# A change to a kernel

A Trainium2 kernel in raw Bass. Each change is traced through the code before it is run; then its result is given, and at the end why.

## The inputs

From the reference program:

~~~python
D_MODEL = 1024
BATCH = 1
SEQ = 512
DEPTH = 2
H_A = 8
D_A = 64
H_I = 4
D_I = 64
TOPK_MAX = 256
H_B = 4
D_B = 64
D_FF = 2816
CONV_W = 3
PLE_DIM = 256
ROPE_THETA = 10000.0
Q_BLOCK = 128
EPS = 1e-6
W_A = H_A * D_A
W_B = H_B * 2 * D_B
N_IN = W_A + D_A + D_A + H_I * D_I + D_I + H_I + 2 * (H_B * 2 * D_B) + W_B + 2 * D_MODEL
DEPTH_2 = 1
CHUNK = 64
N_PREV_CHUNKS = 8
BAND = (N_PREV_CHUNKS + 1) * CHUNK
HEAD_DIM = 64
N_HEADS_ATTN = 8
N_HEADS_RWKV = 8
D_ATTN = N_HEADS_ATTN * HEAD_DIM
D_RWKV = N_HEADS_RWKV * HEAD_DIM
REL_CLIP = 128
DECAY_LORA = 64
AAA_LORA = 64
MV_LORA = 32
GATE_LORA = 160
N_GROUPS = 4
EXPERTS_PER_GROUP = 8
N_EXPERTS = N_GROUPS * EXPERTS_PER_GROUP
TOP_K_IN_GROUP = 2
D_EXPERT = 256
D_PLE = 256
DEEPNORM_ALPHA = (2 * DEPTH_2) ** 0.25
DEEPNORM_BETA = (8 * DEPTH_2) ** -0.25
LN_EPS = 1e-5
GN_EPS = 64e-5
NEG_INF = -1e30
Q0 = 0
K0 = D_ATTN
V0 = 2 * D_ATTN
RW0 = 3 * D_ATTN
RW_COLS = 3 * D_RWKV + DECAY_LORA + AAA_LORA + GATE_LORA
def setup_inputs(seed=0):
    out = dict(first_inputs(seed))
    for name, value in second_inputs(seed + 1).items():
        if name != "x":
            out[name + "_2"] = value
    return out
def setup_inputs(seed=0):
    import zlib
    import numpy as np
    out = dict(_drawn_inputs(seed))
    spreads = {}
    factors = {'g_qa': 5.098,
     'g_ka': 5.593,
     'lam_q1': 2.971,
     'lam_k2': 2.721,
     'g_ple_norm': 3.547,
     'rel_bias_2': 44.139,
     'decay_up_2': 6.228,
     'aaa_base_2': 8.0,
     'k_k_2': 200.0,
     'k_a_2': 8.0,
     'r_k_2': 3.493,
     'gn_g_2': 30.923,
     'gn_b_2': 78.153,
     'router_grp_bias_2': 6.672,
     'router_exp_bias_2': 22.042}
    for name, (base, spread) in spreads.items():
        noise = np.random.default_rng([zlib.crc32(name.encode()), seed]).standard_normal(out[name].shape)
        drawn = base * np.exp(spread * noise) if base else spread * noise
        out[name] = __import__('jax').numpy.asarray(drawn.astype(out[name].dtype))
    for name, factor in factors.items():
        out[name] = (out[name] * factor).astype(out[name].dtype)
    return out
~~~

## The kernel

This version passes the check below. Parts that the changes do not touch are left out, as marked.

~~~python
import math
from contextlib import ExitStack
import numpy as np
import concourse.bass as bass
from concourse import mybir
F32 = mybir.dt.float32
F32R = mybir.dt.float32r
ALU = mybir.AluOpType
ACT = mybir.ActivationFunctionType
AX = mybir.AxisListType
T = 512
D = 1024
KT = 8
NEG = -1.0e30
GONE = -3.0e38
EPS = 1e-6
LN_EPS = 1e-5
GN_EPS = 64e-5
# ... lines 19 to 24 stand in the diff
    at = 0
    def put(name, a):
        nonlocal at
        a = np.asarray(a, np.float32).reshape(128, -1)
        parts[name] = (at, at + a.shape[1])
        at += a.shape[1]
        out.append(a)
    p = np.arange(128)
    put("ident", np.eye(128))
    put("ones", np.ones((128, 128)))
    put("blk", (p[:, None] // 64) == (p[None, :] // 64))
    swap = (p // 64) * 64 + (p % 64 + 32) % 64
    put("rot", (p[:, None] == swap[None, :]))
    inv = (np.float32(1) / np.power(np.float32(10000), np.arange(0, 64, 2, dtype=np.float32) / np.float32(64))).astype(np.float32)
    ang = (np.arange(T, dtype=np.float32)[:, None] * inv[None, :]).astype(np.float64).T
    cos, sin = np.cos(ang)[p % 32], np.sin(ang)[p % 32]
    put("cos", cos)
    put("sin", np.where((p % 64 < 32)[:, None], -sin, sin))
    x = np.arange(T)
    put("causal", np.where(x[None, :] - 384 <= p[:, None], 0.0, NEG))
    put("chunk", np.where(p[:, None] < 64, NEG, 0.0) * np.ones((1, 64)))
    s = (p % 64)[:, None]
    t = np.arange(64)[None, :]
    put("eye", s == t)
    put("tri", np.concatenate([s < t, s <= t], axis=1))
# ... lines 50 to 52 left out
    hs = np.zeros((128, 4, 8))
# ... lines 54 to 62 left out
    return np.concatenate(out, axis=1), parts
def small_columns():
    at = 0
    parts = {}
# ... lines 67 to 73 left out
        parts[name] = (at, at + n)
        at += n
    return parts, at
class Queue:
    def __init__(self, engine, sem, name):
        self.engine, self.sem, self.name = engine, sem, name
        self.count = 0
        self.seen = {}
    def w(self, *tickets):
        for t in tickets:
            if t is None:
                continue
            if isinstance(t, list):
                self.w(*t)
                continue
            sem, name, value = t
            if self.seen.get(name, 0) < value:
                self.engine.wait_ge(sem, value)
                self.seen[name] = value
    def inc(self, ins):
        self.count += 1
        ins.then_inc(self.sem, 1)
        return (self.sem, self.name, self.count)
    def last(self):
        return (self.sem, self.name, self.count) if self.count else None
class Slot:
    def __init__(self, ap):
        self.ap = ap
        self.free = []
class Pool:
    def __init__(self, aps):
        self.slots = [Slot(a) for a in aps]
    def get(self):
        assert self.slots, "no slot is free"
        return self.slots.pop(0)
    def put(self, slot, *tickets):
        slot.free = list(tickets)
        self.slots.append(slot)
def program(nc, A, out, sizes, cparts, stop=None, dbg=None):
# ... lines 113 to 115 left out
    with ctx:
        def sb(name, shape, dt=F32):
            return ctx.enter_context(nc.sbuf_tensor(name, shape, dt))
        def sem(name):
            return ctx.enter_context(nc.semaphore(name))
        pe, dve, act, pool, sync = nc.tensor, nc.vector, nc.scalar, nc.gpsimd, nc.sync
        P = Queue(pe, sem("s_pe"), "pe")
        V = Queue(dve, sem("s_dve"), "dve")
        S = Queue(act, sem("s_act"), "act")
        G = Queue(pool, sem("s_pool"), "pool")
        Y = Queue(sync, None, "sync")
        class Dma:
            def __init__(self, name):
                self.sem, self.name, self.n = sem(name), name, 0
            def start(self, queue, dst, src):
                self.n += 16
                queue.engine.dma_start(dst, src).then_inc(self.sem, 16)
                return (self.sem, self.name, self.n)
        hT = sb("hT", [128, KT, T])
        XH = sb("XH", [128, KT, T], F32R)
        XL = sb("XL", [128, KT, T], F32R)
        raw = sb("raw", [128, 2, BLK])
        wh = sb("wh", [128, 3, BLK], F32R)
        wl = sb("wl", [128, 3, BLK], F32R)
        cst = sb("cst", [128, n_const])
        sml = sb("sml", [128, n_small])
        NAR = 15120
        base = (nc.sbuf_base + 31) // 32 * 32
# ... lines 144 to 151 stand in the diff
        def K(name, j=None):
            a, b = sp[name]
            return sml[:, a:b] if j is None else sml[:, a + j:a + j + 1]
        banks = Pool([ctx.enter_context(nc.psum_tensor(f"bank{i}", [128, T], F32))[:, :] for i in range(8)])
        scratch = Pool([scr[:, i, :] for i in range(9)])
        def everything():
            return [P.last(), V.last(), S.last(), G.last()]
        d_c, d_s, d_x = Dma("d_c"), Dma("d_s"), Dma("d_x")
        t_c = d_c.start(Y, cst[:, :], A["consts"])
        t_s = d_s.start(Y, sml[:, :], A["small"])
        t_x = d_x.start(Y, hT[:, :, :], A["xT"])
        for q in (P, V, S, G):
            q.w(t_c, t_s, t_x)
        d_raw = [Dma(f"d_raw{i}") for i in range(2)]
        class Stream:
            def __init__(self):
                self.loaded = 0
                self.split = 0
                self.used = 0
                self.raw_t = []
                self.split_t = []
                self.done = {}
            def load(self):
                n = self.loaded
                if n >= len(sizes):
                    return
                if n >= 2:
                    Y.w(*self.split_t[n - 2])
                k = sizes[n]
                self.raw_t.append(d_raw[n % 2].start(Y, raw[:, n % 2, 0:k], A["W"][n, :, 0:k]))
                self.loaded += 1
            def cut(self):
                n = self.split
                if n >= len(sizes):
                    return
                k = sizes[n]
                r, h, l = raw[:, n % 2, 0:k], wh[:, n % 3, 0:k], wl[:, n % 3, 0:k]
                if n >= 3:
                    S.w(self.done[n - 3])
                    V.w(self.done[n - 3])
                S.w(self.raw_t[n])
                th = S.inc(act.activation(h, r, ACT.Copy))
                V.w(th, self.raw_t[n])
                tl = V.inc(dve.tensor_tensor(l, r, h.bitcast(F32), ALU.subtract))
                self.split_t.append((th, tl))
                self.split += 1
                self.load()
            def next(self, n_cols):
                n = self.used
                self.used += 1
                while self.split <= n:
                    self.cut()
                P.w(*self.split_t[n])
                k = sizes[n]
                return [x[:, n % 3, 0:k].rearrange("p (k n) -> p k n", n=n_cols) for x in (wh, wl)]
            def finished(self, ticket):
                self.done[self.used - 1] = ticket
                while self.split < self.used + 2:
                    if self.split >= len(sizes) or (self.split >= 3 and self.split - 3 not in self.done):
                        break
                    self.cut()
        stream = Stream()
        for _ in range(2):
# ... lines 215 to 235 left out
        def products(ps, w, x, ks, c0, c1, first, last):
            h, l = w
            n = len(ks)
            for i, (k, xh, xl) in enumerate(ks):
# ... lines 240 to 242 left out
                mm = pe.matmul(ps, l[:, k, c0:c1], xh, start=False, stop=z)
            return P.inc(mm)
        def linear(n_cols, ks, evac, step=3):
            w = stream.next(n_cols)
            got = []
            for i in range((n_cols + 127) // 128):
                m = min(128, n_cols - 128 * i)
                b = banks.get()
                P.w(*b.free)
                t = products(b.ap[0:m, :], w, None, ks, 128 * i, 128 * i + m, True, True)
                got.append((b, t))
            stream.finished(t)
            for i, (b, t) in enumerate(got):
                evac(i, b, t)
            settle(3)
            background(step)
        def natural(n_cols, evac):
            h, l = stream.next(n_cols)
            got = []
            for ti in range(4):
# ... lines 263 to 265 left out
                for k in range(KT):
                    pe.matmul(b.ap[:, 0:n_cols], XH[:, k, tt], h[:, k, :], start=k == 0, stop=False)
                    pe.matmul(b.ap[:, 0:n_cols], XL[:, k, tt], h[:, k, :], start=False, stop=False)
                    mm = pe.matmul(b.ap[:, 0:n_cols], XH[:, k, tt], l[:, k, :], start=False, stop=k == KT - 1)
# ... lines 270 to 275 left out
        xk = [(k, XH[:, k, :], XL[:, k, :]) for k in range(KT)]
# ... lines 277 to 293 left out
        def total(acc, t_acc, ones="ones"):
# ... lines 295 to 299 left out
        def inverse_root(b, t, scale, eps):
# ... lines 301 to 305 left out
            t2 = S.inc(act.activation(r.ap, r.ap, ACT.Sqrt))
# ... lines 307 to 309 left out
        def split_x(dh, dl, src, *tickets):
            S.w(*tickets)
            th = S.inc(act.activation(dh, src, ACT.Copy))
            V.w(th, *tickets)
            return V.inc(dve.tensor_tensor(dl, src, dh.bitcast(F32), ALU.subtract))
# ... lines 315 to 330 left out
        def layer_norm(g, b_, j, split=True):
# ... lines 332 to 347 left out
            for k in range(KT):
                V.w(t)
                t1 = V.inc(dve.scalar_tensor_tensor(out=hT[:, k, :], in0=hT[:, k, :], scalar=K(g, j + k), in1=r.ap,
# ... lines 351 to 359 left out
        def rope(dst, t_dst, scale=None):
# ... lines 361 to 365 left out
            t1 = V.inc(dve.tensor_tensor(u.ap, b.ap, C("sin"), ALU.mult))
            banks.put(b, t1)
            G.w(t_dst, t)
            t2 = G.inc(pool.tensor_tensor(dst, dst, C("cos"), ALU.mult))
# ... lines 370 to 372 left out
            if scale is not None:
                sb_, ts = scale
# ... lines 375 to 378 left out
        class HeadNorm:
            def __init__(self, n):
                self.n = n
                self.b = banks.get()
                P.w(*self.b.free)
                self.tiles = []
            def add(self, dst, gain, b, t):
# ... lines 386 to 388 left out
                ts = S.inc(act.activation(s.ap, b.ap, ACT.Square))
# ... lines 390 to 393 left out
                a, _ = cparts["hsel"]
# ... lines 395 to 398 left out
            def close(self, put):
# ... lines 400 to 405 left out
                t2 = S.inc(act.activation(r.ap[0:n, :], r.ap[0:n, :], ACT.Sqrt))
# ... lines 407 to 409 left out
                a, _ = cparts["hbr"]
# ... lines 411 to 421 left out
        cols = [0]
# ... lines 423 to 425 left out
        def probs(q, k, mask, n, scale, tq, got):
# ... lines 427 to 435 left out
            t2 = V.inc(dve.tensor_scalar(tz(c + 1), tz(c), -1.0, None, ALU.mult))
# ... lines 437 to 444 left out
        def turned(s, t, ti, got):
# ... lines 446 to 448 left out
            for j in range(ti + 1):
                mm = pe.transpose(b.ap[:, 128 * j:128 * j + 128], s.ap[:, 128 * j:128 * j + 128], C("ident"))
# ... lines 451 to 460 left out
        def attend(q, k, v, mask, ti, tq, acc, out_ap, first, finish):
            n = 128 * (ti + 1)
            got = []
# ... lines 464 to 472 left out
            for j in range(ti + 1):
                mm = pe.matmul(out_ap(acc[0]), v(j), o.ap[:, 128 * j:128 * j + 128], start=j == 0, stop=j == ti)
# ... lines 475 to 479 left out
        def A_(off, n):
            return ar[:, off:off + n]
        def A3(off, k, n=T):
            return ar[:, off:off + k * n].rearrange("p (k n) -> p k n", n=n)
        def evac_add(n0):
            def f(i, b, t):
                V.w(t)
                banks.put(b, V.inc(dve.tensor_tensor(hT[:, n0 + i, :], b.ap, hT[:, n0 + i, :], ALU.add)))
            return f
# ... lines 489 to 493 left out
        def gated_branches(XA, XB, t_in, c0):
# ... lines 495 to 497 left out
            for j in range(4):
                sg = {}
                def gate(which):
                    def f(i, b, t):
                        s = scratch.get()
                        S.w(t, *s.free)
                        ts = S.inc(act.activation(s.ap, b.ap, ACT.Sigmoid))
# ... lines 505 to 511 left out
                done = []
# ... lines 513 to 520 left out
                for i, which, b, t in done:
                    s, ts = sg[which, i]
# ... lines 523 to 528 left out
                    else:
                        t1 = V.inc(dve.tensor_tensor(s.ap, b.ap, s.ap, ALU.mult))
                        banks.put(b, t1)
                        V.w(t0, t1)
                        t2 = V.inc(dve.tensor_tensor(o, o, s.ap, ALU.add))
# ... lines 534 to 539 left out
        def first_layer(li):
# ... lines 541 to 550 left out
            QB, KB, VB = take(2048), take(2048), take(2048)
# ... lines 552 to 770 left out
            for c in FCH:
# ... lines 772 to 776 left out
                for j in range(0, c, 2):
                    conv = {}
                    def evac_conv(which, j=j):
                        def f(i, b, t):
# ... lines 781 to 786 left out
                            t1 = V.inc(dve.scalar_tensor_tensor(out=s.ap[:, 1:T], in0=b.ap[:, 0:T - 1],
# ... lines 788 to 831 left out
            for j in range(4):
                def f(i, b, t, j=j):
# ... lines 834 to 838 left out
                    t1 = V.inc(dve.tensor_tensor(s.ap, s.ap, pp[:, 2 * j + i, :], ALU.mult))
                    V.w(t1)
                    t1 = V.inc(dve.tensor_tensor(hT[:, 2 * j + i, :], hT[:, 2 * j + i, :], s.ap, ALU.add))
# ... lines 842 to 863 left out
        def bc(ap, shape):
            return ap.to_broadcast(shape)
# ... lines 866 to 869 left out
        fence = everything()
# ... lines 871 to 903 left out
        last = {}
# ... lines 905 to 912 left out
        def out_of(h):
            r0 = 64 * (h % 2)
            return lambda b: b.ap[r0:r0 + 64, 128 * (h // 2):128 * (h // 2) + 128]
        jobs = []
        for ti in range(4):
            n = 128 * (ti + 1)
            acc = []
            for h in range(8):
                r0 = 64 * (h % 2)
# ... lines 922 to 929 left out
        fence = everything()
# ... lines 931 to 938 left out
        def mixed(dst, b, t, col, rows=128):
# ... lines 940 to 942 left out
            t1 = V.inc(dve.scalar_tensor_tensor(out=dst[:, 1:T], in0=b.ap[0:rows, 0:T - 1], scalar=K("mu", col)[0:rows, :],
# ... lines 944 to 965 left out
        LR, MK = ar[:, 10752:11776], ar[:, 11776:12800]
        X, XT, T1, Lm = (A_(12800 + 512 * i, 512) for i in range(4))
# ... lines 968 to 977 left out
        for j in range(4):
# ... lines 979 to 1002 left out
            t, src = t_lw, lw
# ... lines 1004 to 1006 left out
            for n_, sh in enumerate((1, 2, 4, 8, 16, 32)):
# ... lines 1008 to 1010 left out
                t1 = V.inc(dve.tensor_tensor(c8(dst)[:, :, sh:64], c8(src)[:, :, sh:64], c8(src)[:, :, 0:64 - sh], ALU.add))
                t2 = S.inc(act.activation(c8(dst)[:, :, 0:sh], c8(src)[:, :, 0:sh], ACT.Copy))
                V.w(t2)
                S.w(t1)
                t, src = [t1, t2], dst
# ... lines 1016 to 1018 left out
            tk = V.inc(dve.tensor_scalar(kkT, kT, K("kk", j), None, ALU.mult))
            s = scratch.get()
            S.w(tk, *s.free)
            ts = S.inc(act.activation(s.ap, kkT, ACT.Square))
# ... lines 1023 to 1078 left out
            for src, dst in ((aT, Bn), (kT, Kn), (vT, Vn)):
                b = banks.get()
                P.w(*b.free)
                for i in range(4):
                    mm = pe.transpose(b.ap[:, 128 * i:128 * i + 128], src[:, 128 * i:128 * i + 128], C("ident"))
# ... lines 1084 to 1090 left out
            for lhs, dst in ((Bz, LR), (Kz, MK)):
                for half in range(2):
                    b = banks.get()
                    P.w(*b.free)
                    for c in range(4 * half, 4 * half + 4):
                        for h in range(2):
                            pr = 64 * (c % 2)
                            col = 128 * (2 * (c // 2 - 2 * half) + h)
                            mm = pe.matmul(b.ap[pr:pr + 64, col:col + 128], lhs[h][:, 64 * c:64 * c + 64],
# ... lines 1100 to 1107 left out
            for c in range(8):
                for h in range(2):
                    pr = 64 * (c % 2)
                    col = 64 * (2 * (c // 2) + h)
                    mm = pe.matmul(b.ap[pr:pr + 64, col:col + 64], AR4[:, c, 0, :],
# ... lines 1113 to 1126 left out
            def small(lhs, rhs):
                b = banks.get()
                P.w(*b.free)
                for c in range(8):
                    for h in range(2):
                        pr = 64 * (c % 2)
                        col = 64 * (2 * (c // 2) + h)
                        mm = pe.matmul(b.ap[pr:pr + 64, col:col + 64], lhs[pr:pr + 64, col:col + 64],
# ... lines 1135 to 1137 left out
            for m in (2, 4, 8, 16, 32):
# ... lines 1139 to 1146 left out
                if m < 32:
                    b1, u1 = small(XT, T1)
                b2, t = small(T1, XT)
# ... lines 1150 to 1158 left out
            gu = scratch.get()
            V.w(*gu.free)
            t_S = None
            for c in range(8):
# ... lines 1163 to 1170 left out
                for h in range(2):
                    hr = 64 * h
                    col = 128 * (2 * cp + h)
                    mm = pe.matmul(o[:, hr:hr + 64], MK[pr:pr + 64, col:col + 64],
# ... lines 1175 to 1180 left out
                for h in range(2):
                    col = 64 * (2 * cp + h)
                    mm = pe.matmul(b.ap[pr:pr + 64, 128 + 64 * h:192 + 64 * h], XT[pr:pr + 64, col:col + 64],
# ... lines 1184 to 1196 left out
                for h in range(2):
# ... lines 1198 to 1202 left out
                    mm = pe.matmul(o, v_[:, hr:hr + 64], MK[pr:pr + 64, col + 64:col + 128], start=False, stop=True,
# ... lines 1204 to 1229 left out
            ts = S.inc(act.activation(s.ap, YT, ACT.Square))
# ... lines 1231 to 1254 left out
        fence = everything()
        for q in (V, S):
            q.w(*fence)
        XA = [arr_r[:, o:o + 2048].rearrange("p (k n) -> p k n", n=T) for o in (4096, 6144)]
        XB = [arr_r[:, o:o + 2048].rearrange("p (k n) -> p k n", n=T) for o in (8192, 10240)]
        t1 = split_x(XA[0], XA[1], ya)
        t2 = split_x(XB[0], XB[1], yr)
        gated_branches(XA, XB, [t1, t2], 0)
        def evac_alpha(n0):
            def f(i, b, t):
                V.w(t)
                banks.put(b, V.inc(dve.scalar_tensor_tensor(out=hT[:, n0 + i, :], in0=hT[:, n0 + i, :], scalar=ALPHA,
                                                            in1=b.ap, op0=ALU.mult, op1=ALU.add)))
            return f
        for j in range(4):
            linear(256, xk, evac_alpha(2 * j))
        t = layer_norm("lng", "lnb", 0)
        if stop == "ln3":
            dump(hT[:, :, :])
            return
        fence = everything()
        for q in (V, S, P):
            q.w(*fence)
        RO = ar[:, 14000:15100]
        def R(a, n, *dims):
            v = RO[:, a:a + n]
# ... lines 1281 to 1286 stand in the diff
        P.w(*b.free)
        for ti in range(4):
            for k in range(KT):
# ... lines 1290 to 1295 stand in the diff
        vv(dve.tensor_tensor(lg, b.ap[:, 0:144].rearrange("p (x y) -> p x y", x=4),
                             bc(K("rbias").unsqueeze(1), [128, 4, 36]), ALU.add))
        banks.put(b, V.last())
        gl, el = lg[:, :, 0:4], lg[:, :, 4:36]
        gm, gs = R(144, 4), R(148, 4)
        gd, oh, eq = R(152, 16, 4, 4), R(168, 16, 4, 4), R(184, 16, 4, 4)
        mx = R(200, 4)
        m1, m2, w1, w2_, dd = R(204, 4), R(208, 4), R(212, 4), R(216, 4), R(220, 4)
        me, oa, ob, qq = R(224, 128, 4, 32), R(352, 128, 4, 32), R(480, 128, 4, 32), R(608, 128, 4, 32)
        comb = R(736, 128, 4, 32)
        def w4(v, n):
            return bc(v.unsqueeze(2), [128, 4, n])
        vv(dve.tensor_reduce(gm, gl, AX.X, ALU.max))
        vv(dve.tensor_tensor(gd, gl, w4(gm, 4), ALU.subtract))
        vv(dve.tensor_scalar(oh, gd, 0.0, None, ALU.is_equal))
        S.w(V.last())
        V.w(S.inc(act.activation(gd, gd, ACT.Exp)))
        vv(dve.tensor_reduce(gs, gd, AX.X, ALU.add))
        vv(dve.reciprocal(gs, gs))
        vv(dve.tensor_tensor(eq, oh, bc(C("gidx").unsqueeze(1), [128, 4, 4]), ALU.mult))
        vv(dve.tensor_reduce(mx, eq, AX.X, ALU.max))
        vv(dve.tensor_tensor(oh, eq, w4(mx, 4), ALU.is_equal))
        vv(dve.tensor_scalar(oh, oh, -1.0, 1.0e30, ALU.add, ALU.mult))
        for g in range(4):
            vv(dve.tensor_tensor(me[:, :, 8 * g:8 * g + 8], el[:, :, 8 * g:8 * g + 8],
                                 w4(oh[:, :, g], 8), ALU.add))
        def first_of(dst, v, m):
            vv(dve.tensor_reduce(m, v, AX.X, ALU.max))
            vv(dve.tensor_tensor(qq, v, w4(m, 32), ALU.is_equal))
            vv(dve.tensor_tensor(qq, qq, bc(C("eidx").unsqueeze(1), [128, 4, 32]), ALU.mult))
            vv(dve.tensor_reduce(mx, qq, AX.X, ALU.max))
            vv(dve.tensor_tensor(dst, qq, w4(mx, 32), ALU.is_equal))
        first_of(oa, me, m1)
        vv(dve.scalar_tensor_tensor(out=me, in0=oa, scalar=-2.0e30, in1=me, op0=ALU.mult, op1=ALU.add))
        first_of(ob, me, m2)
        vv(dve.tensor_tensor(dd, m2, m1, ALU.subtract))
        S.w(V.last())
        V.w(S.inc(act.activation(dd, dd, ACT.Exp)))
        vv(dve.tensor_scalar(w1, dd, 1.0, None, ALU.add))
# ... lines 1335 to 1393 stand in the diff
            return
        fence = everything()
        for q in (V, S, Y):
            q.w(*fence)
        pt = A3(0, 2)
        ph = arr_r[:, 1024:2048].rearrange("p (k n) -> p k n", n=T)
        pl = arr_r[:, 2048:3072].rearrange("p (k n) -> p k n", n=T)
        pp = A3(4096, 8)
        t = d_p.start(Y, pt, A["pT"][2])
        for k in range(2):
            t1 = split_x(ph[:, k, :], pl[:, k, :], pt[:, k, :], t)
        P.w(t1)
        embed(ph, pl, pp)
        for j in range(4):
            def f_e(i, b, t, j=j):
                s = scratch.get()
                S.w(t, *s.free)
                ts = S.inc(act.activation(s.ap, b.ap, ACT.Sigmoid))
                banks.put(b, ts)
                V.w(ts)
                t1 = V.inc(dve.tensor_tensor(s.ap, s.ap, pp[:, 2 * j + i, :], ALU.mult))
                V.w(t1)
                t1 = V.inc(dve.scalar_tensor_tensor(out=hT[:, 2 * j + i, :], in0=hT[:, 2 * j + i, :], scalar=ALPHA,
                                                    in1=s.ap, op0=ALU.mult, op1=ALU.add))
                scratch.put(s, t1)
            linear(256, xk, f_e)
# ... lines 1420 to 1423 left out
def weight_blocks(W):
    blocks = []
    def cols(w, idx, k0=0, k1=None):
        w = w[128 * k0:(128 * k1 if k1 else None)]
        k = w.shape[0] // 128
        return w.reshape(k, 128, w.shape[1])[:, :, idx].transpose(1, 0, 2).reshape(128, -1)
    r = np.arange
    for i in range(2):
# ... lines 1432 to 1439 left out
        for j in range(4):
            s = r(256 * j, 256 * j + 256)
            blocks += [cols(w, 2500 + s), cols(w, 3524 + s)]
            blocks.append(np.concatenate([cols(W["w_branch_a"][i], s), cols(W["w_branch_b"][i], s)], axis=1))
        for j in range(4):
            blocks.append(cols(W["w_out"][i], r(256 * j, 256 * j + 256)))
        f0 = 0
        for c in FCH:
            for j in range(0, c, 2):
                s = r(128 * (f0 + j), 128 * (f0 + j) + 256)
                blocks += [cols(W["w_up"][i], s), cols(W["w_up"][i], 2816 + s)]
            for j in range(4):
                blocks.append(cols(W["w_down"][i], r(256 * j, 256 * j + 256), f0, f0 + c))
            f0 += c
        blocks.append(cols(W["w_ple_proj"][i], r(1024)))
        for j in range(4):
            blocks.append(cols(W["w_ple_gate"][i], r(256 * j, 256 * j + 256)))
    w = W["w_in_2"][0]
    for c in (r(0, 512), r(512, 1024), r(1024, 1536)):
        blocks += [cols(w, c[:256]), cols(w, c[256:])]
    RW = 1536
    blocks.append(cols(w, r(RW + 1536, RW + 1792)))
    blocks.append(cols(w, r(RW + 1792, RW + 1824)))
    for j in range(4):
        s = r(RW + 128 * j, RW + 128 * j + 128)
        blocks += [cols(w, np.concatenate([s, 512 + s])), cols(w, 1024 + s)]
    for j in range(4):
        s = r(256 * j, 256 * j + 256)
        blocks += [cols(w, 3360 + s), cols(w, 4384 + s)]
# ... lines 1469 to 1484 stand in the diff
    W = {k: np.asarray(v) for k, v in inp.items()}
    consts, cparts = const_table()
    parts, n_small = small_columns()
    small = np.zeros((128, n_small), np.float32)
    def put(name, a):
        x, y = parts[name]
        small[:, x:y] = a
    def twice(v):
        return np.concatenate([v, v])[:, None]
    for i in range(2):
        put(f"gmix{i}", columns(W["g_mix_norm"][i]))
        for n, s in (("gqa", "g_qa"), ("gka", "g_ka"), ("gqb", "g_qb"), ("gkb", "g_kb")):
            put(f"{n}{i}", twice(W[s][i]))
        put(f"gsub{i}", W["g_subln"][i][:, None])
        a, _ = parts[f"lam{i}"]
        for j, s in enumerate(("lam_q1", "lam_k1", "lam_q2", "lam_k2")):
# ... lines 1501 to 1504 left out
        put(f"cb{i}", columns(W["conv_b"][i]))
# ... lines 1506 to 1508 left out
    a, _ = parts["mu"]
# ... lines 1510 to 1517 left out
    put("lnb", columns(W["ln_b_2"][0].reshape(-1)))
    put("rbias", np.concatenate([W["router_grp_bias_2"][0], W["router_exp_bias_2"][0]])[None, :])
    wr = np.concatenate([W["router_grp_2"][0], W["router_exp_2"][0]], axis=1)
    put("wrt", wr.reshape(8, 128, 36).transpose(1, 0, 2).reshape(128, -1))
    lora = np.zeros((4, 128, 384), np.float32)
    for j in range(4):
        c = slice(128 * j, 128 * j + 128)
        lora[j, 0:64, 0:128] = W["decay_up_2"][0][:, c]
        lora[j, 64:128, 0:128] = W["aaa_up_2"][0][:, c]
        lora[j, :, 128:256] = W["gate_up_2"][0][0:128, c]
        lora[j, 0:32, 256:384] = W["gate_up_2"][0][128:160, c]
    dist = 384 + np.arange(128)[:, None] - np.arange(512)[None, :]
    bias = W["rel_bias_2"][:, np.clip(dist, -128, 128) + 128]
    p_all = np.concatenate([W["p"][:, 0], W["p_2"][:, 0]])
    tiles = {
        "lora": lora,
        "bias": np.ascontiguousarray(bias.transpose(1, 0, 2).reshape(128, -1)),
        "consts": consts,
        "small": small,
        "xT": np.ascontiguousarray(W["x"][0].T.reshape(8, 128, 512).transpose(1, 0, 2)),
        "pT": np.ascontiguousarray(p_all.transpose(0, 2, 1).reshape(3, 2, 128, 512).transpose(0, 2, 1, 3)),
    }
    blocks = weight_blocks(W)
    sizes = [b.shape[1] for b in blocks]
    big = np.zeros((len(blocks), 128, BLK), np.float32)
# ... lines 1543 to 1548 stand in the diff
    from concourse.bass_utils import run_bass_kernel_spmd as _run
    tiles, sizes, cparts = lay_out(inputs)
    nc = _bacc.Bacc("TRN2", target_bir_lowering=False, num_devices=1)
    arrays, args = {}, {}
    for name, a in tiles.items():
        arrays[f"in_{name}"] = a
        args[name] = nc.dram_tensor(f"in_{name}", a.shape, mybir.dt.from_np(a.dtype), kind="ExternalInput").ap()
    out = nc.dram_tensor("out_y", (128, 8, 512), F32, kind="ExternalOutput").ap()
    program(nc, args, out, sizes, cparts)
    r = _run(nc, [arrays], core_ids=[0])
    y = np.asarray(r.results[0]["out_y"])
    return y.transpose(1, 0, 2).reshape(1024, 512).T.reshape(1, 512, 1024)
~~~

## The check

Each version is built for the chip and then run in the instruction-level simulator with its race detector on. The run must end, and the outputs must be finite and agree with the reference within bounds. A version can fail by a data race, a semaphore race, a deadlock, NaN or inf, wrong values, a read of memory that it has not written, or a refusal by the build. The simulator fills memory that was never written with NaN and refuses most reads of bytes that still belong to an earlier tile.

## Change 1, to the kernel above

~~~diff
--- before.py
+++ after.py
@@ -19,6 +19,9 @@
 ALPHA = 2.0 ** 0.25
 BLK = 2048
 FCH = [8, 8, 6]
+NT = 39
+MOEC = 13624
+POOL_CUTS = (2, 5)
 def const_table():
     parts = {}
     out = []
@@ -144,8 +147,13 @@
         ar = sb("arena", [128, NAR])
         rounded = nc.alloc_sbuf_tensor_at("arena_rounded", [128, NAR], F32R, offset=base)
         arr_r = rounded[:, :]
+        slots = sb("slots", [128, 2, NT], mybir.dt.int32)
+        owner = sb("owner", [1, 128], mybir.dt.int32)
+        xtok = nc.dram_tensor("xtok", (T, D), F32, kind="Internal").ap()
+        ytok = nc.dram_tensor("ytok", (2 * T, D), F32, kind="Internal").ap()
         scr = sb("scr", [128, 9, T])
         tiny = sb("tiny", [128, 256])
+        weight = tiny[:, 0:8]
         def C(name):
             a, b = cparts[name]
             return cst[:, a:b]
@@ -1281,6 +1289,9 @@
             if len(dims) == 2:
                 return v.rearrange("p (x y) -> p x y", x=dims[0])
             return v
+        d_m = Dma("d_m")
+        Y.w(*fence)
+        t_cm = d_m.start(Y, A_(MOEC, A["moec"].shape[1]), A["moec"])
         lg = R(0, 144, 4, 36)
         wrt = K("wrt").rearrange("p (k n) -> p k n", n=36)
         b = banks.get()
@@ -1290,6 +1301,21 @@
                 mm = pe.matmul(b.ap[:, 36 * ti:36 * ti + 36], hT[:, k, 128 * ti:128 * ti + 128], wrt[:, k, :],
                                start=k == 0, stop=k == KT - 1)
         t = P.inc(mm)
+        xn = A3(8192, 4, 1024)
+        d_t = Dma("d_t")
+        for ti in range(4):
+            for half in range(2):
+                b1 = banks.get()
+                P.w(*b1.free)
+                for k in range(4):
+                    mm = pe.transpose(b1.ap[:, 128 * k:128 * k + 128],
+                                      hT[:, 4 * half + k, 128 * ti:128 * ti + 128], C("ident"))
+                t1 = P.inc(mm)
+                S.w(t1)
+                t1 = S.inc(act.activation(xn[:, ti, 512 * half:512 * half + 512], b1.ap, ACT.Copy))
+                banks.put(b1, t1)
+            Y.w(t1)
+            t_tok = d_t.start(Y, xtok[128 * ti:128 * ti + 128, :], xn[:, ti, :])
         def vv(ins):
             V.w(V.inc(ins))
         V.w(t)
@@ -1335,59 +1361,271 @@
         vv(dve.reciprocal(w1, w1))
         vv(dve.tensor_tensor(w1, w1, gs, ALU.mult))
         vv(dve.tensor_tensor(w2_, w1, dd, ALU.mult))
-        vv(dve.tensor_tensor(oa, oa, w4(w1, 32), ALU.mult))
-        vv(dve.tensor_tensor(ob, ob, w4(w2_, 32), ALU.mult))
-        vv(dve.tensor_tensor(comb, oa, ob, ALU.add))
+        cm = A_(MOEC, A["moec"].shape[1])
+        V.w(t_cm)
+        P.w(t_cm)
+        before, count_to = cm[:, 0:128], cm[:, 128:256]
+        tile_to, pair, upto, part = cm[:, 256:256 + NT], cm[:, 256 + NT:264 + NT], cm[0:32, 264 + NT:328 + NT], \
+            cm[:, 328 + NT:329 + NT]
+        onehot_p, onehot_t = A3(12288, 8, 128), A3(12288 + 1024, 8, NT)
+        oab, rank, owned, basis = qq, R(480, 128, 4, 32), R(736, 8), R(744, 64)
+        prod = R(808, 128, 4, 32)
+        place, tile_, over = R(936, 8), R(944, 8), R(952, 8)
+        fidx, gidx_ = R(960, NT), R(1000, NT)
+        vv(dve.tensor_copy(weight[:, 0:4], w1))
+        vv(dve.tensor_copy(weight[:, 4:8], w2_))
+        vv(dve.tensor_tensor(oab, oa, ob, ALU.add))
+        b, b2 = banks.get(), banks.get()
+        P.w(*b.free, *b2.free, V.last())
+        for ti in range(4):
+            for tj in range(ti):
+                pe.matmul(b.ap[:, 32 * ti:32 * ti + 32], C("ones"), oab[:, tj, :], start=tj == 0, stop=False)
+            mm = pe.matmul(b.ap[:, 32 * ti:32 * ti + 32], before, oab[:, ti, :], start=ti == 0, stop=True)
+        t = P.inc(mm)
+        for ti in range(4):
+            mm = pe.matmul(b2.ap[0:32, 0:1], oab[:, ti, :], C("ones")[:, 0:1], start=ti == 0, stop=ti == 3)
+        t2 = P.inc(mm)
+        V.w(t2)
+        vv(dve.tensor_scalar(owned[0:32, 0:1], b2.ap[0:32, 0:1], 0.0, None, ALU.is_gt))
+        for j in (1, 2, 3):
+            vv(dve.scalar_tensor_tensor(out=owned[0:32, 0:1], in0=b2.ap[0:32, 0:1], scalar=128.0 * j,
+                                        in1=owned[0:32, 0:1], op0=ALU.is_gt, op1=ALU.add))
+        banks.put(b2, V.last())
+        b2 = banks.get()
+        P.w(*b2.free, V.last())
+        t2 = P.inc(pe.matmul(b2.ap[:, 0:64], owned[0:32, 0:1].to_broadcast([32, 128]), upto, start=True, stop=True))
+        V.w(t)
+        vv(dve.tensor_copy(rank, b.ap[:, 0:128].rearrange("p (x y) -> p x y", x=4)))
+        banks.put(b, V.last())
+        V.w(t2)
+        vv(dve.tensor_copy(basis, b2.ap[:, 0:64]))
+        banks.put(b2, V.last())
+        vv(dve.tensor_scalar(prod[:, 0, :], basis[:, 32:64], part, None, ALU.is_le))
+        vv(dve.tensor_reduce(owned[:, 1:2], prod[:, 0, :], AX.X, ALU.add))
+        vv(dve.tensor_scalar(owned[:, 1:2], owned[:, 1:2], 31.0, None, ALU.min))
         b = banks.get()
         P.w(*b.free, V.last())
-        for ti in range(4):
-            mm = pe.transpose(b.ap[0:32, 128 * ti:128 * ti + 128], comb[:, ti, :], C("ident"))
-        t = P.inc(mm)
-        cT = ar[0:32, 13000:13512]
-        S.w(t)
-        t = S.inc(act.activation(cT, b.ap[0:32, :], ACT.Copy))
-        banks.put(b, t)
-        P.w(t)
-        for k in range(KT):
-            t = V.inc(dve.tensor_scalar(hT[:, k, :], hT[:, k, :], ALPHA, None, ALU.mult))
-        V.w(t)
-        uh = arr_r[:, 0:4096].rearrange("p (k n) -> p k n", n=T)
-        ul = arr_r[:, 4096:8192].rearrange("p (k n) -> p k n", n=T)
-        for g4 in range(8):
-            fence = [P.last()]
-            S.w(*fence)
-            V.w(*fence)
-            for e4 in range(4):
-                e = 4 * g4 + e4
-                cb = scratch.get()
+        t_own = P.inc(pe.matmul(b.ap[0:1, 0:128], owned[:, 1:2], C("ident"), start=True, stop=True))
+        V.w(t_own)
+        vv(dve.tensor_copy(owner[0:1, :], b.ap[0:1, 0:128]))
+        banks.put(b, V.last())
+        Y.w(V.last())
+        for c_, one in ((0, oa), (1, ob)):
+            vv(dve.tensor_tensor(prod, one, rank, ALU.mult))
+            vv(dve.tensor_reduce(place[:, 4 * c_:4 * c_ + 4], prod, AX.X, ALU.add))
+            vv(dve.tensor_tensor(prod, one, bc(basis[:, 0:32].unsqueeze(1), [128, 4, 32]), ALU.mult))
+            vv(dve.tensor_reduce(tile_[:, 4 * c_:4 * c_ + 4], prod, AX.X, ALU.add))
+        vv(dve.tensor_scalar(over, place, 128.0, None, ALU.is_ge))
+        for j in (2, 3):
+            vv(dve.scalar_tensor_tensor(out=over, in0=place, scalar=128.0 * j, in1=over, op0=ALU.is_ge, op1=ALU.add))
+        vv(dve.tensor_tensor(tile_, tile_, over, ALU.add))
+        vv(dve.scalar_tensor_tensor(out=place, in0=over, scalar=-128.0, in1=place, op0=ALU.mult, op1=ALU.add))
+        for x in range(8):
+            V.inc(dve.tensor_scalar(onehot_p[:, x, :], count_to, place[:, x:x + 1], None, ALU.is_equal))
+            t = V.inc(dve.tensor_scalar(onehot_t[:, x, :], tile_to, tile_[:, x:x + 1], pair[:, x:x + 1],
+                                        ALU.is_equal, ALU.mult))
+        b = banks.get()
+        P.w(*b.free, t)
+        for x in range(8):
+            mm = pe.matmul(b.ap[:, 0:NT], onehot_p[:, x, :], onehot_t[:, x, :], start=x == 0, stop=x == 7)
+        V.w(P.inc(mm))
+        vv(dve.tensor_scalar(fidx, b.ap[:, 0:NT], 4096.0, None, ALU.add))
+        banks.put(b, V.last())
+        vv(dve.tensor_copy(slots[:, 1, :], fidx))
+        vv(dve.tensor_scalar(gidx_, fidx, 512.0, -512.0, ALU.is_ge, ALU.mult))
+        vv(dve.tensor_tensor(gidx_, gidx_, fidx, ALU.add))
+        vv(dve.tensor_copy(slots[:, 0, :], gidx_))
+        assert len(scratch.slots) == 9
+        fence = everything() + [t_tok]
+        for q in (V, S, P, G, Y):
+            q.w(*fence)
+        flat = "p a b -> p (a b)"
+        xe = [scr[:, 2 * i:2 * i + 2, :].rearrange(flat) for i in range(3)]
+        act_ = [scr[:, 6 + i, 0:256] for i in range(2)]
+        ye = [A_(8192 + 1024 * i, 1024) for i in range(2)]
+        xs = [[arr_r[:, 10240 + 2048 * w_ + 1024 * i:11264 + 2048 * w_ + 1024 * i].rearrange("p (k n) -> p k n", n=128)
+               for w_ in range(2)] for i in range(2)]
+        hs = [arr_r[:, 14336 + 256 * w_:14592 + 256 * w_].rearrange("p (k n) -> p k n", n=128) for w_ in range(2)]
+        for i in range(3):
+            t = V.inc(dve.memset(xe[i], 0.0))
+        G.w(t)
+        order = []
+        for i in range(NT):
+            order += [(i, 0), (i, 1)] + ([(i - 1, 2)] if i else [])
+        order.append((NT - 1, 2))
+        d_e = [Dma(f"d_e{i}") for i in range(4)]
+        class Experts:
+            def __init__(self):
+                self.loaded = self.split = self.used = 0
+                self.raw_t, self.split_t, self.done = [], [], []
+                for _ in range(4):
+                    self.load()
+            def load(self):
+                n = self.loaded
+                if n >= len(order):
+                    return
+                if n >= 4:
+                    Y.w(*self.split_t[2 * (n - 4)], *self.split_t[2 * (n - 4) + 1])
+                i, part_ = order[n]
+                e = nc.values_load(owner[0:1, i:i + 1], engines=[mybir.EngineType.SP], min_val=0, max_val=31)
+                src = A["WE"][bass.ds(e, 1), part_, :, :].rearrange("o p n -> p (o n)")
+                self.raw_t.append(d_e[n % 4].start(Y, A_(2048 * (n % 4), 2048), src))
+                self.loaded += 1
+            def cut(self):
+                n = self.split
+                if n >= 2 * len(order):
+                    return
+                r = A_(2048 * (n // 2 % 4) + 1024 * (n % 2), 1024)
+                s_ = n % 4
+                h, l = (x[:, 2 * s_:2 * s_ + 2, :].rearrange(flat) for x in (XH, XL))
+                free = self.done[n - 4] if n >= 4 else None
+                Q, eng = (G, pool) if n % 6 in POOL_CUTS else (V, dve)
+                S.w(free, self.raw_t[n // 2])
+                th = S.inc(act.activation(h, r, ACT.Copy))
+                Q.w(free, th, self.raw_t[n // 2])
+                tl = Q.inc(eng.tensor_tensor(l, r, h.bitcast(F32), ALU.subtract))
+                self.split_t.append((th, tl))
+                self.split += 1
+                if n % 2:
+                    self.load()
+            def next(self, n_cols):
+                n = self.used
+                self.used += 1
+                while self.split <= n:
+                    self.cut()
+                P.w(*self.split_t[n])
+                s_ = n % 4
+                return [x[:, 2 * s_:2 * s_ + 2, :].rearrange(flat).rearrange("p (k n) -> p k n", n=n_cols)
+                        for x in (XH, XL)]
+            def finished(self, ticket):
+                self.done.append(ticket)
+                while self.split < min(self.used + 3, 2 * len(order)):
+                    self.cut()
+        experts = Experts()
+        d_g = [Dma(f"d_g{i}") for i in range(3)]
+        d_y = [Dma(f"d_y{i}") for i in range(2)]
+        t_gather, t_scatter, turned_t, xs_t, xs_read = {}, {}, {}, {}, {}
+        def gather(i):
+            if i >= NT:
+                return
+            G.w(turned_t.get(i - 3))
+            d = d_g[i % 3]
+            d.n += 16
+            pool.indirect_dma_start(xe[i % 3], None, xtok, bass.IndirectOffsetOnAxis(ap=slots[:, 0, i:i + 1], axis=0),
+                                    bounds_check=T - 1, oob_is_err=False).then_inc(d.sem, 16)
+            t_gather[i] = (d.sem, d.name, d.n)
+        def tokens(i):
+            if i >= NT:
+                return
+            P.w(t_gather[i])
+            two = []
+            for half in range(2):
                 b = banks.get()
                 P.w(*b.free)
-                t = P.inc(pe.matmul(b.ap, C("ident")[0:32, e:e + 1].to_broadcast([32, 128]), cT, start=True, stop=True))
-                S.w(t, *cb.free)
-                t_cb = S.inc(act.activation(cb.ap, b.ap, ACT.Copy))
-                banks.put(b, t_cb)
-                sg = {}
-                def f_gate(i, b, t):
-                    s = scratch.get()
-                    S.w(t, *s.free)
-                    ts = S.inc(act.activation(s.ap, b.ap, ACT.Silu))
-                    banks.put(b, ts)
-                    V.w(ts, t_cb)
-                    sg[i] = (s, V.inc(dve.tensor_tensor(s.ap, s.ap, cb.ap, ALU.mult)))
-                def f_up(i, b, t):
-                    s, ts = sg[i]
-                    V.w(t, ts)
-                    t1 = V.inc(dve.tensor_tensor(s.ap, b.ap, s.ap, ALU.mult))
-                    banks.put(b, t1)
-                    sg["t"] = split_x(uh[:, 2 * e4 + i, :], ul[:, 2 * e4 + i, :], s.ap, t1)
-                    scratch.put(s, sg["t"])
-                linear(256, xk, f_gate)
-                linear(256, xk, f_up)
-                scratch.put(cb, sg["t"])
-            P.w(sg["t"])
-            ku = [(k, uh[:, k, :], ul[:, k, :]) for k in range(8)]
-            for j in range(4):
-                linear(256, ku, evac_add(2 * j))
+                for k in range(4):
+                    kk = 4 * half + k
+                    mm = pe.transpose(b.ap[:, 128 * k:128 * k + 128], xe[i % 3][:, 128 * kk:128 * kk + 128], C("ident"))
+                two.append((b, P.inc(mm)))
+            turned_t[i] = two[1][1]
+            for half, (b, t) in enumerate(two):
+                src = b.ap.rearrange("p (k n) -> p k n", n=128)
+                kk = slice(4 * half, 4 * half + 4)
+                xs_t[i] = split_x(xs[i % 2][0][:, kk, :], xs[i % 2][1][:, kk, :], src, t, xs_read.get(i - 2))
+                banks.put(b, xs_t[i])
+            gather(i + 3)
+        def hidden(i):
+            b = banks.get()
+            P.w(*b.free, xs_t[i])
+            xh, xl = xs[i % 2]
+            for q in range(4):
+                h, l = experts.next(512)
+                for kk in range(2):
+                    k = 2 * q + kk
+                    pe.matmul(b.ap, xh[:, k, :], h[:, kk, :], start=k == 0, stop=False)
+                    pe.matmul(b.ap, xl[:, k, :], h[:, kk, :], start=False, stop=False)
+                    mm = pe.matmul(b.ap, xh[:, k, :], l[:, kk, :], start=False, stop=k == 7)
+                t = P.inc(mm)
+                experts.finished(t)
+            xs_read[i] = t
+            s = act_[i % 2]
+            S.w(t, hid_t.get(i - 2))
+            ts = S.inc(act.activation(s, b.ap[:, 0:256], ACT.Silu))
+            V.w(ts)
+            t1 = V.inc(dve.tensor_tensor(s, s, b.ap[:, 256:512], ALU.mult))
+            banks.put(b, t1)
+            return s, t1
+        hid_t = {}
+        def turn_hidden(i, s, t1):
+            b = banks.get()
+            P.w(*b.free, t1)
+            for k in range(2):
+                mm = pe.transpose(b.ap[:, 128 * k:128 * k + 128], s[:, 128 * k:128 * k + 128], C("ident"))
+            hid_t[i] = P.inc(mm)
+            hid_t["x"] = split_x(hs[0], hs[1], b.ap[:, 0:256].rearrange("p (k n) -> p k n", n=128), hid_t[i])
+            banks.put(b, hid_t["x"])
+        def down(i):
+            two = [banks.get(), banks.get()]
+            P.w(*two[0].free, *two[1].free, hid_t["x"])
+            for kt in range(2):
+                h, l = experts.next(512)
+                for half in range(2):
+                    o = two[half].ap
+                    pe.matmul(o, hs[0][:, kt, :], h[:, half, :], start=kt == 0, stop=False)
+                    pe.matmul(o, hs[1][:, kt, :], h[:, half, :], start=False, stop=False)
+                    mm = pe.matmul(o, hs[0][:, kt, :], l[:, half, :], start=False, stop=kt == 1)
+                t = P.inc(mm)
+                experts.finished(t)
+            y_ = ye[i % 2]
+            S.w(t, t_scatter.get(i - 2))
+            ta = S.inc(act.activation(y_[:, 0:512], two[0].ap, ACT.Copy))
+            banks.put(two[0], ta)
+            V.w(t, t_scatter.get(i - 2))
+            tb = V.inc(dve.tensor_copy(y_[:, 512:1024], two[1].ap))
+            banks.put(two[1], tb)
+            G.w(ta, tb)
+            d = d_y[i % 2]
+            d.n += 16
+            pool.indirect_dma_start(ytok, bass.IndirectOffsetOnAxis(ap=slots[:, 1, i:i + 1], axis=0), y_, None,
+                                    bounds_check=2 * T - 1, oob_is_err=False).then_inc(d.sem, 16)
+            t_scatter[i] = (d.sem, d.name, d.n)
+        for i in range(3):
+            gather(i)
+        tokens(0)
+        for i in range(NT):
+            s, t1 = hidden(i)
+            tokens(i + 1)
+            if i:
+                down(i - 1)
+            turn_hidden(i, s, t1)
+        down(NT - 1)
+        fence = everything() + [t_scatter[NT - 1], t_scatter[NT - 2]]
+        for q in (V, S, P, G, Y):
+            q.w(*fence)
+        y2 = [A3(4096 * c_, 4, 1024) for c_ in range(2)]
+        d_r = [Dma(f"d_r{i}") for i in range(4)]
+        got = []
+        for ti in range(4):
+            for c_ in range(2):
+                r0 = T * c_ + 128 * ti
+                t = d_r[ti].start(Y, y2[c_][:, ti, :], ytok[r0:r0 + 128, :])
+            got.append(t)
+        eight = [banks.get() for _ in range(8)]
+        for b in eight:
+            P.w(*b.free)
+        for ti in range(4):
+            S.w(got[ti])
+            t = S.inc(act.activation(y2[0][:, ti, :], y2[0][:, ti, :], ACT.Copy, scale=weight[:, ti:ti + 1]))
+            V.w(t, got[ti])
+            t = V.inc(dve.scalar_tensor_tensor(out=y2[0][:, ti, :], in0=y2[1][:, ti, :], scalar=weight[:, 4 + ti:5 + ti],
+                                               in1=y2[0][:, ti, :], op0=ALU.mult, op1=ALU.add))
+            P.w(t)
+            for k in range(KT):
+                t = P.inc(pe.transpose(eight[k].ap[:, 128 * ti:128 * ti + 128],
+                                       y2[0][:, ti, 128 * k:128 * k + 128], C("ident")))
+                if ti == 3:
+                    V.w(t)
+                    banks.put(eight[k], V.inc(dve.scalar_tensor_tensor(
+                        out=hT[:, k, :], in0=hT[:, k, :], scalar=ALPHA, in1=eight[k].ap, op0=ALU.mult, op1=ALU.add)))
         layer_norm("lng", "lnb", 8)
         if stop == "ln4":
             dump(hT[:, :, :])
@@ -1469,16 +1707,25 @@
         blocks.append(np.concatenate([cols(W["w_branch_attn_2"][0], s), cols(W["w_branch_rwkv_2"][0], s)], axis=1))
     for j in range(4):
         blocks.append(cols(W["w_out_2"][0], r(256 * j, 256 * j + 256)))
-    for g4 in range(8):
-        for e in range(4 * g4, 4 * g4 + 4):
-            blocks += [cols(W["exp_gate_2"][0, e], r(256)), cols(W["exp_up_2"][0, e], r(256))]
-        down = W["exp_down_2"][0, 4 * g4:4 * g4 + 4].reshape(1024, 1024)
-        for j in range(4):
-            blocks.append(cols(down, r(256 * j, 256 * j + 256)))
     blocks.append(cols(W["ple_proj_2"][0], r(1024)))
     for j in range(4):
         blocks.append(cols(W["ple_gate_2"][0], r(256 * j, 256 * j + 256)))
     return blocks
+def expert_weights(W):
+    gu = np.concatenate([W["exp_gate_2"][0], W["exp_up_2"][0]], axis=2)
+    gu = gu.reshape(32, 2, 4, 128, 512).transpose(0, 1, 3, 2, 4).reshape(32, 2, 128, BLK)
+    dn = W["exp_down_2"][0].reshape(32, 2, 128, 1024).transpose(0, 2, 1, 3).reshape(32, 1, 128, BLK)
+    return np.ascontiguousarray(np.concatenate([gu, dn], axis=1))
+def slot_consts():
+    p = np.arange(128)[:, None]
+    x = np.arange(8)[None, :]
+    upto = np.zeros((128, 64))
+    e = np.arange(32)
+    upto[0:32, 0:32] = e[:, None] < e[None, :]
+    upto[0:32, 32:64] = e[:, None] <= e[None, :]
+    parts = [p < np.arange(128)[None, :], np.arange(128)[None, :] + 0 * p, np.arange(NT)[None, :] + 0 * p,
+             128 * x + p - 4096, upto, p]
+    return np.concatenate([np.asarray(a, np.float32) for a in parts], axis=1)
 def columns(v):
     return np.asarray(v).reshape(-1, 128).T
 def lay_out(inp):
@@ -1543,6 +1790,8 @@
     for i, b in enumerate(blocks):
         big[i, :, :b.shape[1]] = b
     tiles["W"] = big
+    tiles["WE"] = expert_weights(W)
+    tiles["moec"] = slot_consts()
     return tiles, sizes, cparts
 def kernel(**inputs):
     import concourse.bacc as _bacc
~~~

### Trace

1. Diff in order.
   - Hunk 1: constants NT=39, MOEC=13624, POOL_CUTS.
   - Hunk 2: SBUF `slots` and `owner` (312 and 512 B), DRAM `xtok` (512 rows) and `ytok` (1024 rows), and `weight` as a view of `tiny`.
   - Hunk 3: loads `moec` into the arena on `d_m`.
   - Hunk 4: transposes hT into `xn`, then stores it to `xtok` on `d_t`.
   - Hunk 5: replaces the dense experts with slot computation, gather, expert loop, scatter and recombination.
   - Hunks 6 and 7: host weights `WE` and constants `moec`.

2. Space. The two sizes sum to 824 B. The widths of `cst` and `sml` are partly left out, so no total can be formed. `slots` comes after `arena_rounded`, so the alias offset is unaffected.

3. Does `moec` fit? Its width is 128+128+39+8+64+1 = 368, and 13624+368 = 13992, below 14000 where RO starts. The cuts are `tile_to` 256:295, `pair` 295:303, `upto` 303:367 and `part` 367:368, in the order of `parts` in `slot_consts`. `xn` spans 8192 to 12288, `onehot_p` 12288 to 13312, and `onehot_t` 13312 to 13624. They touch without overlapping. V and P wait on `t_cm` before use.

4. Token store. Each ACT copy waits on `t1` from PE, and ACT is in order, so `Y.w(t1)` after the second half covers both halves. The four stores share `d_t`, and only the final value 64 is awaited. That needs all four complete, as the Trainium skill's DMA page requires of a full count. `t_tok` sits in the fence before any gather.

5. Is NT enough? There are 1024 pairs over 32 experts, so the sum of ceil(n/128) is at most 32 + 992/128, which rounds down to 39. It is enough.

6. PSUM groups in the rank matmul. For ti=0 only `before` runs, with start True. For ti=3 there are three `ones` matmuls, the first with start, then `before` with stop. Each group finishes before the next start clears the bank's bits, so no partial sum is lost. `b2` accumulates four matmuls into 32 partitions. That agrees with the PSUM page of the Trainium skill.

7. Do the small R regions overlap anything live? The printed base layout is `me, oa, ob, qq = R(224..), R(352..), R(480..), R(608..)`. The new line reads `oab, rank, owned, basis = qq, R(480, 128, 4, 32), R(736, 8), R(744, 64)`. `oab` takes 608 to 736; `qq` is dead there. `owned`, `basis`, `prod` (808 to 936), `place`, `tile_`, `over`, `fidx` (960 to 999) and `gidx_` (1000 to 1039) are disjoint. `rank` at 480 to 608 is exactly `ob`.

8. Is `ob` dead by then? Its order of use is:
   - `vv(dve.tensor_tensor(oab, oa, ob, ALU.add))` reads it.
   - `vv(dve.tensor_copy(rank, b.ap[:, 0:128]...))` overwrites it.
   - `for c_, one in ((0, oa), (1, ob))` reads it again.
   So the second trip has `one` equal to `rank`. `prod` is rank squared, and `place[:, 4:8]` is the sum of squares over 32 experts. `tile_[:, 4:8]` is the sum of rank times basis. Nothing rewrites the one-hot between. The accesses are all in DVE order with waits, so this is no race, only bad data.

9. Following the numbers. For c_=0 the slots are correct. For c_=1, take token 300. Its ranks over 32 experts sum to 600, mean near 19 for even routing, so the sum of squares is above 11000. `over` reaches at most 3, and place stays above 10000, so it matches no column of `count_to`. Its tile sum also passes 38. `onehot_p` for that token is all zero, so no slot holds its second pair. A real second-choice slot therefore reads 0, `fidx` becomes 4096, and `gidx_` becomes 4096-512 = 3584. Both exceed T-1 and 2T-1, so the gather and the scatter skip it with `oob_is_err=False`.

10. Token 0. Its rank row is all zero, giving place 0, tile 0. If that slot holds a first choice of value v, the sum is (v-4096)+(512-4096), and adding 4096 gives v-3584, a negative index. Its treatment by the indirect DMA is not stated in the Trainium skill. Only a few early tokens can fall this way.

11. Who writes `ytok` rows 512 to 1023? Only scatters whose index is 512 or more, meaning x of 4 to 7. By step 9 nearly all of those are missing, so most of these rows are never written. The recombination still loads `ytok[r0:r0+128]` with r0 = 512+128*ti into `y2[1]`. DVE then reads it in `in0=y2[1][:, ti, :], scalar=weight[:, 4 + ti:5 + ti]`. Memory never written holds NaN, so `y2[0]`, the transposes and hT become NaN in those token columns. The final output carries it.

12. Remaining synchronisation.
    - Gather i waits on `turned_t[i-3]`, and tokens(i) waits on the gather's full count.
    - Scatter i reuses `ye[i%2]` only after `t_scatter[i-2]`, awaited by ACT and DVE.
    - Expert load n=4 waits on splits 0 and 1. Cut n=4 waits on `done[0]`.
    - XH and XL use slot n%4, two rows each, which is eight rows.
    - The closing fence waits on the last scatter of each of two semaphores, whose earlier ones were already awaited.
    - `owner` is written by DVE and `Y.w(V.last())` precedes the register loads.
    - `min(…, 31)` keeps unused tiles in range.

13. GpSimd legality. Its added operands are `r`, `h`, `l`, `xe`, `y_` and `slots` in SBUF, and `xtok` and `ytok` in DRAM. PSUM is read only by ACT and DVE. For the `eight` banks, all eight are back in the pool after `down(NT-1)`.

14. Weighing. The overwrite of `ob` by `rank` happens on every schedule. It drops the second-choice slots, leaves most of `ytok`'s upper half unwritten, and the recombination spreads the NaN fill into hT. A refusal over a negative index or the unwritten read itself is possible, as are finite wrong values if that DRAM held zeros. NaN is the forecast first failure.

Verdict before the run: it produces NaN or inf (chance of passing: 3 in 100).

### Result

The version produced NaN or inf.

~~~text
NonfiniteError: ytok has 130048 nan elements, 99.21875%
~~~

## Trying a fix

Step 8's overwrite of `ob` by `rank` fits: 130048 of 131072 elements are 127 rows of a 128 by 1024 `ytok` load, likely rows 512 to 639. `rank` needs storage that is dead; `me`, last read by `first_of(ob, me, m2)`, has the right shape.

~~~diff
--- before.py
+++ after.py
@@ -1369,5 +1369,5 @@
             cm[:, 328 + NT:329 + NT]
         onehot_p, onehot_t = A3(12288, 8, 128), A3(12288 + 1024, 8, NT)
-        oab, rank, owned, basis = qq, R(480, 128, 4, 32), R(736, 8), R(744, 64)
+        oab, rank, owned, basis = qq, me, R(736, 8), R(744, 64)
         prod = R(808, 128, 4, 32)
         place, tile_, over = R(936, 8), R(944, 8), R(952, 8)
~~~

With `rank` at 224 to 352, `ob` keeps its one-hot rows, so every second choice gets a slot and a `ytok` row, filling all 1024 rows. No space is added, and `me` has no later reader. All its accesses after the copy are ordered on the Vector queue. The remaining risk is a fault that the NaN hid in the recombination, where the printed waits and row counts look sound. A pass is likely. Chance of passing: 93 in 100.

The patched version passed the check.

The pass confirms that, with `rank` on the dead `me`, no NaN and no later fault shows in the check; the patched version was not run on a chip. The patch cures the fault: both choices keep their one-hot rows. It adds no wait and gives up no part of the change. By the printed lines `R(0, 128, 4, 32)`, inside `lg`, would serve too, since `lg` is dead by then; that place was not run.

## Why change 1 failed

The deciding rule, that a one-hot must survive until its last read, comes from the code; the waits on the Vector queue keep the order of accesses but do not preserve the old value. Before the change `ob` was safe: it was only scaled in place and added into `comb`, which has its own bytes, and nothing else was placed on it. A chip would be harmed: the slot arithmetic is wrong there too, and stale DRAM would be combined (not run).

The trace in hindsight. The forecast of NaN was right. Steps 7 and 8 decided it, by placing `rank` on `ob` and finding the later read in `for c_, one`. Step 9's numbers recount: ranks that sum to 600 at token 300, squares that sum to at least 11250, `over` at most 3. Step 11 likely names the right rows, but NaN in `hT`, which step 14 repeats, and "The final output carries it" were not shown: the message names `ytok` itself, so the check objected at that data. The count fits step 11's "nearly all of those are missing", since it leaves one row's worth of that load written; which token is not printed. Step 10's negative index stays open for the failing version. The pass of the patched version bears out the choice of fault in step 14.

To carry over. When a change places new temporaries in a shared scratch region, list, for every older name on the same bytes, the last read of the value it holds, including reads through a loop variable such as `one`, before accepting the first write.
